# A change to a kernel

A Trainium2 kernel in raw Bass. Each change is traced through the code before it is run; then its result is given, and at the end why.

## The inputs

From the reference program:

~~~python
D_MODEL = 1024
BATCH = 1
SEQ = 128
DEPTH = 2
DEC_BATCH = 1
DEC_SEQ = 512
PAST_LEN = 128
GRID_W = 64
HEAD_DIM = 64
N_GROUPS = 4
GROUP_WIDTH = D_MODEL // N_GROUPS
N_HEADS = GROUP_WIDTH // HEAD_DIM
D_FF = ((8 * D_MODEL // 3 + 255) // 256) * 256
N_MOD = 9
GLA_RANK = 16
GLA_TAU = 16.0
CHUNK = 64
Q_BLOCK = 128
NA_KH = 8
NA_KW = 16
NA_QC = 16
NA_KCB = NA_QC + NA_KW
ROPE_BASE = 10000.0
EPS = 1e-6
SPLIT_SIZES = (GROUP_WIDTH,) * 4 + (2 * GLA_RANK,) + (GROUP_WIDTH,) * 3 + (GROUP_WIDTH,) * 4 + (2 * N_HEADS, 2 * N_HEADS) + (GROUP_WIDTH,) * 4
N_IN = sum(SPLIT_SIZES)
SPLIT_POINTS = tuple(int(s) for s in np.cumsum(SPLIT_SIZES)[:-1])
kernel_name = 'hybrid_diffusion_step'
~~~

The reference program's inputs, by name, type and shape:

~~~text
x_prompt: float32 [1, 128, 1024]
x_sample: float32 [1, 512, 1024]
cache_na_k: float32 [1, 2, 4, 128, 64]
cache_na_v: float32 [1, 2, 4, 128, 64]
state_gla: float32 [1, 2, 2, 4, 64, 64]
state_mlstm_C: float32 [1, 2, 2, 4, 64, 64]
state_mlstm_n: float32 [1, 2, 2, 4, 64]
state_mlstm_m: float32 [1, 2, 2, 4]
state_ret: float32 [1, 2, 2, 4, 64, 64]
c: float32 [1, 1024]
c_ctx: float32 [1024]
w_mod: float32 [2, 1024, 9216]
b_mod: float32 [2, 9216]
norm_w: float32 [2, 6, 1024]
ffn_w1: float32 [2, 2, 1024, 2816]
ffn_w3: float32 [2, 2, 1024, 2816]
ffn_w2: float32 [2, 2, 2816, 1024]
w_in: float32 [2, 1024, 3888]
w_out: float32 [2, 1024, 1024]
gla_w_a2: float32 [2, 2, 16, 256]
gla_b_a: float32 [2, 2, 256]
gla_norm_w: float32 [2, 64]
na_rpb: float32 [2, 4, 15, 31]
mlstm_b_i: float32 [2, 2, 4]
mlstm_b_f: float32 [2, 2, 4]
ret_decay: float32 [2, 2, 4]
ret_norm_w: float32 [2, 64]
~~~

## The kernel

This version passes the check below. Parts that the changes do not touch are left out, as marked.

~~~python
import concourse.bass as bass
from concourse import mybir
from contextlib import ExitStack
FP = mybir.dt.float32
FR = mybir.dt.float32r
ALU = mybir.AluOpType
ACT = mybir.ActivationFunctionType
AXX = mybir.AxisListType.X
P = 128
DM = 1024
KT = DM // P
SEQ, DEC = 128, 512
NTOK = SEQ + DEC
NT = NTOK // P
HALF = NTOK // 2
DEPTH = 2
FF = 2816
FT = FF // P
HD = 64
NH = 4
GW = NH * HD
EPS = 1e-6
BANK = 512
GF_T = FT // 2
SLOTS = 2
SLOT_W = 2 * DM
# ... lines 27 to 31 left out
MOD_U = 3 * KT // 2
U_FFN = (MOD_U, 0, 94)
GRP_U = (GF_T + MOD_U + KT, 0, GF_T + KT)
U_GATES = U_FFN[0] + 2 * GRP_U[0]
U_C = U_GATES + 1
U_A = U_C + 4
U_D = U_A + 4
U_B = U_D + 4
# ... lines 40 to 45 stand in the diff
                  ("anti", 2 * P), ("block", P), ("blockn", SW), ("diff", 2 * P), ("posrow", 2 * P),
                  ("poscol", 2), ("carry", NTOK)):
# ... lines 48 to 50 left out
PARAMS = {}
# ... lines 52 to 54 left out
    PARAMS[_name] = (_at, _w)
    _at += _w
PARAM_W = _at
def build(nc, I, O):
    ctx = ExitStack()
    with ctx:
        def sb(name, words):
            return ctx.enter_context(nc.sbuf_tensor(name, [P, words], FP))
        sems = []
        def sem(name):
            s = ctx.enter_context(nc.semaphore(name))
            sems.append(s)
            return s
        xT = sb("xT", KT * NTOK)[:, :].rearrange("p (k n) -> p k n", k=KT)
        raw = sb("raw", SLOTS * SLOT_W)
        const = sb("const", CONST_W)
        par = sb("par", PARAM_W)
        modS = sb("modS", 9 * KT * 2)[:, :].rearrange("p (m c) -> p m c", c=2)
        gs_all = sb("gs", 3 * KT * 2)[:, :].rearrange("p (s m c) -> p s m c", s=3, c=2)
        gg_all = sb("gg", 3 * KT * 2)[:, :].rearrange("p (s m c) -> p s m c", s=3, c=2)
        cond = sb("cond", KT * 2)[:, :].rearrange("p (m c) -> p m c", c=2)
        mrow = sb("mrow", 256)
        rstd = sb("rstd", NTOK)
        small = sb("small", 256)
        def split_sb(name, words):
# ... lines 80 to 86 stand in the diff
        a2 = nc.alloc_sbuf_tensor_at("hidden", [P, 2, GF_T * NTOK], FR, offset=arena_at)[:, :, :]\
            .rearrange("p s (k n) -> p s k n", k=GF_T)
        ps = ctx.enter_context(nc.psum_tensor("ps", [P, 8 * BANK], FP))
        def C(name, parts=P):
            a, w = CONSTS[name]
            return const[0:parts, a:a + w]
        def W(name, parts=P):
# ... lines 94 to 97 left out
        def tiles(ap, n):
            return ap.rearrange("p (t n) -> p t n", t=n)
        sqb = area(2 * GF_T * NTOK, NTOK)
        yT = tiles(area(ARENA_W - KT * NTOK, KT * NTOK), KT)
# ... lines 102 to 139 left out
        SB = [area(T0 + NTOK * i, NTOK) for i in (0, 1)]
        PT = area(T0 + 1280, NTOK)
        rpb = area(T0 + 1920, NH * 14 * HD)
        ident, ones = C("ident"), C("ones")
        causal = C("causal").rearrange("p (z i) -> p z i", z=2)
        anti = C("anti").rearrange("p (z i) -> p z i", z=2)
# ... lines 146 to 152 stand in the diff
        turn_begun = sem("turn_begun")
# ... lines 154 to 160 stand in the diff
        cat_hi = sem("cat_hi")
        cat_split = sem("cat_split")
# ... lines 163 to 166 left out
        unit_done = sem("unit_done")
        unit_evac = sem("unit_evac")
        par_loaded = sem("par_loaded")
        mod_ready = sem("mod_ready")
        sq_ready = sem("sq_ready")
        ss_done = sem("ss_done")
        rstd_ready = sem("rstd_ready")
        hmul_ready = sem("hmul_ready")
        h_ready = sem("h_ready")
# ... lines 176 to 215 left out
        na_e = sem("na_e")
        na_pt = sem("na_pt")
        na_ptc = sem("na_ptc")
# ... lines 219 to 221 left out
        cond_ready = sem("cond_ready")
        y_out = sem("y_out")
        UD = lambda n: n + 1 + SLOTS
# ... lines 225 to 231 stand in the diff
        Z = lambda g, z: g * 2 + z + 1
        HEADS = [(h // 2, h % 2) for h in range(NH)]
        order = lambda z: (1, 2, 3, 4) if z == 0 else (4, 3, 2, 1)
        def acc(base):
            return ps[:, base:base + 2 * BANK].rearrange("p (a n) -> p a n", a=2)[:, :, 0:HALF]
        def halves(ap):
            return ap.rearrange("p (a n) -> p a n", a=2)
# ... lines 239 to 245 stand in the diff
                sp.dma_start(const[:, :], I["const"]).then_inc(start, 16)
                sp.dma_start(xT, I["x"]).then_inc(start, 16)
                sp.dma_start(cond, I["cond"]).then_inc(start, 16)
                sp.wait_ge(start, 48)
            @block.scalar
            def _(act):
# ... lines 252 to 371 stand in the diff
                                                  k == 0, k == nk - 1)
# ... lines 373 to 402 stand in the diff
                            else:
                                with pe.Fori(0, GF_T // 2) as i:
                                    for u in range(2):
# ... lines 406 to 414 stand in the diff
                    def features(n, x=h2):
                        base = claim(n)
                        w = split_ap(n, KT * 256).rearrange("p s (k m c) -> p s k m c", k=KT, m=2)
                        for m in range(2):
                            last = feature_major(base + 2 * m * BANK, w[:, :, :, m], x)
                        last.then_inc(unit_done, 1)
                    def tokens(n):
                        base = claim(n)
# ... lines 423 to 428 left out
                        last.then_inc(unit_done, 1)
# ... lines 430 to 438 stand in the diff
                        for t in range(NT):
# ... lines 440 to 446 left out
                        def scores(t):
# ... lines 448 to 450 left out
                            if g == G_C:
                                for f, a in HEADS:
                                    row = z * 32 + 2 * f + a
# ... lines 454 to 486 left out
                    def concat(c):
                        pe.wait_ge(fin_ready, c)
                        for f in range(2):
                            for t in range(NT):
# ... lines 491 to 510 stand in the diff
                    tokens(U_C + 2)
                    tokens(U_C + 3)
                    pe.wait_ge(unit_evac, EV(U_C + 3))
# ... lines 514 to 520 left out
                    for z in range(2):
                        for f in range(2):
                            c = 7 * BANK + (z * 2 + f) * NT
                            for a in range(2):
                                row = z * 32 + 2 * f + a
# ... lines 526 to 541 left out
                    pe.wait_ge(unit_evac, EV(U_A + 3))
# ... lines 543 to 582 left out
                    pe.wait_ge(unit_evac, EV(U_B + 2))
# ... lines 584 to 586 left out
                    def na_scores(b):
                        t, h = b // NH, b % NH
                        f, a = HEADS[h]
                        if b >= 2:
                            pe.wait_ge(na_read, b - 1)
                        rows = slice(a * HD, (a + 1) * HD)
                        c = a * 2 * BANK
                        q = FM[rows, f, t * P:(t + 1) * P]
                        if t == 0:
                            last = mm(ps[:, c:c + P], q, FM[rows, 2 + f, 0:P], start=True, stop=True)
                        else:
# ... lines 598 to 612 stand in the diff
                        o = (6 + b % 2) * BANK
                        for j in range(n):
                            v = vb[:, 0, :] if t == 0 else vb[:, 1 + j, :] if j < NT - 1 else vc
                            last = mm(ps[:, o:o + HD], PT[:, j * P:(j + 1) * P], v[:, h * HD:(h + 1) * HD],
# ... lines 617 to 625 stand in the diff
                    pe.wait_ge(cat_split, KT)
                    for q in range(4):
# ... lines 628 to 634 stand in the diff
                    def fn(out, in_, f, **kw):
                        return act.activation(out, in_, f, **kw)
                    def ln_exp():
                        act.preload_act_table_set("natural_log_exp_and_others")
                    def norm(v, n0, per):
                        for k in range(KT):
                            if v % 2 == 0:
                                if v:
                                    act.wait_ge(x_ready, KT * (v // 2 - 1) + k + 1)
                                last = fn(yT[:, k, :], xT[:, k, :], ACT.Square)
# ... lines 645 to 651 stand in the diff
                        act.wait_ge(ss_done, v + 1)
                        fn(halves(rstd[:, :]), acc(0), ACT.Ln, scale=1.0 / DM, bias=eps)
# ... lines 654 to 674 stand in the diff
                            act.wait_ge(na_out, 32)
                            act.wait_ge(st_out, 6 * 16)
                            act.wait_ge(m_out, 16)
                        for grp in range(2):
                            n = U_FFN[s] + grp * GRP_U[s]
                            c = j * FT + grp * GF_T
                            hi = a2[:, 0].rearrange("p k n -> p (k n)")
                            if s == 0:
                                with act.Fori(0, GF_T) as i:
                                    one(n, i, hi[:, bass.ds(i * NTOK, NTOK)], c, 1)
                            else:
                                with act.Fori(0, GF_T // 2) as i:
                                    for u in range(2):
                                        one(n + u, i, hi[:, bass.ds(i * (2 * NTOK) + u * NTOK, NTOK)], c + u, 2)
                                one(n + GF_T - 1, 0, a2[:, 0, GF_T - 1, :], c + GF_T - 1, 0)
# ... lines 690 to 699 left out
                    def head_rstd(c):
# ... lines 701 to 704 left out
                        fn(small[:, 64:84], small[:, 64:84], ACT.Exp, scale=-0.5).then_inc(nrm_out, 1)
# ... lines 706 to 708 left out
                    def state_in(g, z):
# ... lines 710 to 712 left out
                        src = I["st_c"][l, z] if g == G_C else I["st_ad"][l, 0 if g == G_A else 1, z]
                        act.dma_start(Sin[:, order(z)[0], :, 0:w], src).then_inc(init_loaded, 16)
                    def state_out(g, z):
                        w = SW if g == G_C else P
# ... lines 717 to 729 stand in the diff
                    norm(1, U_GATES - KT, 1)
# ... lines 731 to 738 left out
                    act.dma_start(O["mm"][l], small[0:64, 0:1]).then_inc(m_out, 16)
# ... lines 740 to 742 left out
                    fn(GM[0:64, :], GM[0:64, :], ACT.Exp, scale=-1.0).then_inc(gate_exp, 1)
# ... lines 744 to 746 left out
                    fn(small[:, 24:44], ps[:, 7 * BANK:7 * BANK + 20], ACT.Copy).then_inc(gate_cols, 1)
                    for z in range(2):
                        for t in range(NT):
                            act.wait_ge(wl_done, z * NT + t + 1)
                            fn(WL[t % 2], WL[t % 2], ACT.Exp).then_inc(w_ready, 1)
# ... lines 752 to 755 left out
                    act.wait_ge(unit_evac, EV(U_C + 3))
                    fn(Oc, Oc, ACT.Sigmoid).then_inc(act_gate, 1)
                    concat(1)
                    act.dma_start(wa2[64:96, :], I["wa2"][l]).then_inc(wa2_loaded, 16)
# ... lines 760 to 811 left out
                    def probs(b):
                        n = P if b < NH else NTOK
                        act.wait_ge(na_max, b + 1)
                        fn(SB[b % 2][:, 0:n], SB[b % 2][:, 0:n], ACT.Exp, bias=small[:, 176 + b:177 + b],
                           accum_out=small[:, 200 + b:201 + b]).then_inc(na_e, 1)
                    def turned(b):
                        n = P if b < NH else NTOK
                        act.wait_ge(na_pt, b + 1)
# ... lines 820 to 824 left out
                        last.then_inc(na_ptc, 1)
# ... lines 826 to 832 left out
                    for c in range(4):
                        for f in range(2):
                            fn(h2[:, 0, CAT_K[c] + f, :], catP[c][:, f, :], ACT.Copy).then_inc(cat_hi, 1)
# ... lines 836 to 839 left out
                    norm(5, U_ALL - KT, 1)
                @block.vector
# ... lines 842 to 870 stand in the diff
                        V.scalar_tensor_tensor(gg_all[:, s], modS[:, m0 + 2 * KT:m0 + 3 * KT, :],
                                               1.0 if s == 1 else 0.5, g(2 * s + 1), ALU.mult, ALU.mult)
                        V.scalar_tensor_tensor(gs_all[:, s], modS[:, m0 + KT:m0 + 2 * KT, :], 1.0, g(2 * s),
# ... lines 874 to 900 stand in the diff
                        dve.drain()
# ... lines 902 to 906 left out
                    def ffn(s, j):
                        lo, hi = (a2[:, p].rearrange("p k n -> p (k n)") for p in (1, 0))
# ... lines 909 to 918 stand in the diff
                            if grp == 0:
                                last = V.tensor_copy(dst, acc(half(n)))
                            else:
                                last = V.tensor_tensor(dst, dst, acc(half(n)), ALU.add)
                            last.then_inc(unit_evac, 1)
                        y0 = ARENA_W - KT * NTOK
                        for grp in range(2):
                            n = U_FFN[s] + grp * GRP_U[s]
                            c = j * FT + grp * GF_T
                            q = MOD_U * (1 + grp)
                            if s == 0:
                                one(n, 0, slice(0, NTOK), c, 1)
                                mod_rows(n + 1, 0)
                                with dve.Fori(0, GF_T - 1) as i:
                                    mod_cols(n + 1, q, i)
                                    one(n + 2, i, bass.ds(i * NTOK + NTOK, NTOK), c + 1, 1)
                                    mod_rows(n + 3, i)
                                mod_cols(n + 2 * GF_T - 1, q + GF_T - 1)
                                mod_rows(n + 2 * GF_T, 0)
                                mod_cols(n + 2 * GF_T, q + GF_T)
                                n += GF_T + MOD_U
                            else:
                                with dve.Fori(0, GF_T // 2) as i:
                                    for u in range(2):
                                        one(n + u, i, bass.ds(i * (2 * NTOK) + u * NTOK, NTOK), c + u, 2)
                                one(n + GF_T - 1, 0, slice((GF_T - 1) * NTOK, GF_T * NTOK), c + GF_T - 1, 0)
                                n += GF_T
                            with dve.Fori(0, KT // 2) as i:
                                for u in range(2):
                                    down(n + u, i, arena[:, bass.ds(i * (2 * NTOK) + (y0 + u * NTOK), NTOK)], grp)
                    def evac_features(n, dst, scale=None):
                        dve.wait_ge(unit_done, UD(n))
# ... lines 951 to 965 left out
                    def scan_group(g, z, bmask, decay):
# ... lines 967 to 1021 left out
                        def output(t):
                            dve.wait_ge(o_done, R(g, z, t))
                            o = (6 + t % 2) * BANK
                            if g == G_C:
# ... lines 1026 to 1028 left out
                                else:
# ... lines 1030 to 1034 left out
                                    V.tensor_tensor(CT[:, t], CT[:, t], out, ALU.add).then_inc(ot_done, 1)
                            elif z == 0:
                                V.tensor_copy(OT[:, t, :], ps[:, o:o + GW]).then_inc(ot_done, 1)
# ... lines 1038 to 1045 left out
                    def head_norm(c, w, gate, centred):
# ... lines 1047 to 1059 left out
                        V.reduce_sum(small[:, 64:84], sq, axis=AXX).then_inc(nrm_in, 1)
# ... lines 1061 to 1064 left out
                        dve.drain()
                        dve.wait_ge(act_gate, c + 1)
# ... lines 1067 to 1079 stand in the diff
                    mod_cols(MOD_U - 1, MOD_U - 1)
                    dve.drain()
# ... lines 1082 to 1089 left out
                    dve.wait_ge(unit_done, UD(U_GATES))
# ... lines 1091 to 1096 left out
                    V.tensor_scalar(halves(GY[0:64, :]), acc(b0 + 2 * BANK)[0:64], gb[0:64, 1:2], None, ALU.add)\
                        .then_inc(unit_evac, 1)
                    dve.drain()
                    dve.sem_inc(gate_pre, 1)
# ... lines 1101 to 1303 left out
            def _(sp):
                sp.dma_start(O["y"], xT).then_inc(y_out, 16)
                sp.wait_ge(y_out, 16)
# ... lines 1307 to 1389 left out
        rows, cols = slice(a * HD, (a + 1) * HD), slice(a * HD, (a + 1) * HD)
# ... lines 1391 to 1408 left out
    I = {k: nc.dram_tensor("in_" + k, a.shape, FP, kind="ExternalInput").ap() for k, a in arrays.items()}
# ... lines 1410 to 1419 left out
    mm = np.stack([o["mm"][:, 0:NH, 0], o["mm"][:, 32:32 + NH, 0]], 1)[None]
# ... lines 1421 to 1424 left out
~~~

## The check

Each version is built for the chip and then run in the instruction-level simulator with its race detector on. The run must end, and the outputs must be finite and agree with the reference within bounds. A version can fail by a data race, a semaphore race, a deadlock, NaN or inf, wrong values, a read of memory that it has not written, or a refusal by the build. The simulator fills memory that was never written with NaN and refuses most reads of bytes that still belong to an earlier tile. The race detector takes semaphore waits and drains, with what follows from them, as order. Queue order serves between TensorE's matmuls and transposes, except in the row-tile case below; on another engine it does not order a compute instruction's write after an earlier compute instruction's read, whatever the distance. It also counts as data races, when nothing orders them, two engines on one PSUM bank and 32-partition quadrant, reads included; two matmuls from different row tiles of one tiling mode into one bank and quadrant; and two Pool instructions in which different Q7 cores both read or both write the same 16 partitions, the cores being counted from each operand's start partition. A wait on an engine's compute instruction covers its earlier compute instructions. Most reads of SBUF or PSUM bytes last written under another tensor's name are refused, padding included.

## Change 1, to the kernel above

~~~diff
--- before.py
+++ after.py
@@ -40,6 +40,11 @@
 U_OUT = U_B + 3
 U_ALL = U_FFN[2] + 2 * GRP_U[2]
 assert U_OUT + 4 == U_FFN[2] and U_ALL == 132
+MODS = set(range(MOD_U))
+for _g in range(2):
+    _n = U_FFN[0] + _g * GRP_U[0]
+    MODS |= {_n + 2 * _f + 1 for _f in range(GF_T)} | {_n + 2 * GF_T}
+SPLIT = [n for n in range(U_ALL) if n not in MODS]
 CONSTS = {}
 _at = 0
 for _name, _w in (("ident", P), ("ones", P), ("rope", NT * 2 * HD), ("namask", HD), ("causal", 2 * P),
@@ -80,7 +85,6 @@
             return ctx.enter_context(nc.sbuf_tensor(name, [P, 2, words], FR))
         h2 = split_sb("h2", KT * NTOK)[:, :, :].rearrange("p s (k n) -> p s k n", k=KT)
         w_split = [split_sb(f"wsplit{i}", SLOT_W) for i in range(SLOTS)]
-        cond2 = ctx.enter_context(nc.sbuf_tensor("cond2", [P, KT, 4], FR))
         ARENA_W = 20020
         arena_at = -(-nc.sbuf_base // 32) * 32
         arena = sb("arena", ARENA_W)
@@ -146,7 +150,6 @@
         rpb_loaded = sem("rpb_loaded")
         wa2_loaded = sem("wa2_loaded")
         loaded = [sem(f"slot{i}_loaded") for i in range(SLOTS)]
-        whi_done = sem("whi_done")
         pool_hi = sem("pool_hi")
         split_done = sem("split_done")
         mrow_ready = sem("mrow_ready")
@@ -154,7 +157,7 @@
         split_begun = sem("split_begun")
         mtr_done = sem("mtr_done")
         a_hi = sem("a_hi")
-        a_mul = sem("a_mul")
+        a_lo = sem("a_lo")
         acc_add = sem("acc_add")
         acc_ready = sem("acc_ready")
         h_hi = sem("h_hi")
@@ -225,7 +228,7 @@
         EV = lambda n: n + 1 + 2
         slot = lambda n: n % SLOTS
         use = lambda n: 16 * (n // SLOTS + 1)
-        SD = lambda n: n + 1 + 2
+        SD = lambda n: SPLIT.index(n) + 1
         half = lambda n: (n % 2) * 4 * BANK
         G_C, G_A, G_D = 0, 1, 2
         R = lambda g, z, t: (g * 2 + z) * NT + t + 1
@@ -239,7 +242,7 @@
         def slot_ap(n, words):
             return raw[:, slot(n) * SLOT_W:slot(n) * SLOT_W + words]
         def split_ap(n, words):
-            return w_split[slot(n)][:, :, 0:words]
+            return w_split[SPLIT.index(n) % SLOTS][:, :, 0:words]
         with nc.Block() as block:
             @block.sync
             def _(sp):
@@ -252,120 +255,130 @@
                 act.wait_ge(start, 48)
                 act.activation(cond, cond, ACT.Silu).then_inc(cond_ready, 1)
                 act.wait_ge(cond_ready, 1)
-                act.activation(cond2[:, :, 0:2], cond, ACT.Copy).then_inc(cond_ready, 1)
-            @block.vector
-            def _(dve):
-                dve.wait_ge(cond_ready, 2)
-                nc.vector.tensor_tensor(cond2[:, :, 2:4], cond, cond2[:, :, 0:2].bitcast(FP), ALU.subtract)
         with nc.Fori(0, DEPTH) as l:
             with nc.Block() as block:
                 @block.sync
                 def _(sp):
                     sp.dma_start(par[:, :], I["par"][l]).then_inc(par_loaded, 16)
-                    def load(n, i2, words, src):
-                        sp.wait_ge(split_done, i2 * 2 + (n + 1))
+                    def load(n, words, src, i=0, du=2, ds=2):
+                        if n - SLOTS in SPLIT:
+                            sp.wait_ge(split_done, i * ds + SD(n - SLOTS))
+                        else:
+                            sp.wait_ge(unit_done, i * du + UD(n - SLOTS))
                         sp.dma_start(slot_ap(n, words), src).then_inc(loaded[slot(n)], 16)
-                    def up(n, i2, row):
-                        load(n, i2, 2 * DM, I["w13"][l, row])
-                    def mod(n, i2, row):
-                        load(n, i2, KT * 256, I["w_mod"][l, row])
                     with sp.Fori(0, MOD_U // 2) as i:
                         for u in range(2):
-                            mod(u, i, i * 2 + u)
+                            load(u, SLOT_W, I["w_mod"][l, i * 2 + u], i)
                     for s, j in ((0, 0), (2, 1)):
                         for grp in range(2):
                             n = U_FFN[s] + grp * GRP_U[s]
                             f0 = j * FT + grp * GF_T
                             if s == 0:
-                                with sp.Fori(0, GF_T) as i:
-                                    up(n, i, i + f0)
-                                    mod(n + 1, i, i + MOD_U * (1 + grp))
-                                mod(n + 2 * GF_T, 0, MOD_U * (1 + grp) + GF_T)
+                                m0 = MOD_U * (1 + grp)
+                                load(n, SLOT_W, I["w13"][l, f0])
+                                load(n + 1, SLOT_W, I["w_mod"][l, m0])
+                                with sp.Fori(0, GF_T - 1) as i:
+                                    load(n + 2, SLOT_W, I["w13"][l, i + (f0 + 1)], i, ds=1)
+                                    load(n + 3, SLOT_W, I["w_mod"][l, i + (m0 + 1)], i)
+                                load(n + 2 * GF_T, SLOT_W, I["w_mod"][l, m0 + GF_T])
                                 n += GF_T + MOD_U
                             else:
                                 with sp.Fori(0, GF_T // 2) as i:
                                     for u in range(2):
-                                        up(n + u, i, i * 2 + (f0 + u))
-                                up(n + GF_T - 1, 0, f0 + GF_T - 1)
+                                        load(n + u, SLOT_W, I["w13"][l, i * 2 + (f0 + u)], i)
+                                load(n + GF_T - 1, SLOT_W, I["w13"][l, f0 + GF_T - 1])
                                 n += GF_T
-                            with sp.Fori(0, KT // 2) as i:
+                            d0 = (2 * j + grp) * KT
+                            for u in range(2):
+                                load(n + u, GF_T * P, I["w2"][l, d0 + u])
+                            with sp.Fori(0, KT // 2 - 1) as i:
                                 for u in range(2):
-                                    load(n + u, i, GF_T * P, I["w2"][l, i * 2 + ((2 * j + grp) * KT + u)])
+                                    load(n + 2 + u, GF_T * P, I["w2"][l, i * 2 + (d0 + 2 + u)], i)
                         if s == 0:
-                            load(U_GATES, 0, KT * 160, I["w_gates"][l])
+                            load(U_GATES, KT * 160, I["w_gates"][l])
                             for q in range(15):
-                                load(U_C + q, 0, KT * 256, I["w_in"][l, q])
+                                load(U_C + q, SLOT_W, I["w_in"][l, q])
                             for q in range(4):
-                                load(U_OUT + q, 0, KT * 256, I["w_out"][l, q])
+                                load(U_OUT + q, SLOT_W, I["w_out"][l, q])
                 @block.gpsimd
                 def _(pool):
-                    pool.wait_ge(split_done, SD(MOD_U - 1))
-                    def split(n, i2, words):
-                        pool.wait_ge(loaded[slot(n)], i2 * 16 + use(n))
-                        pool.wait_ge(unit_done, i2 * 2 + (n + 1))
+                    def split(n, words, i=0, du=2):
+                        pool.wait_ge(loaded[slot(n)], i * (8 * du) + use(n))
+                        k = SPLIT.index(n)
+                        if k >= SLOTS:
+                            pool.wait_ge(unit_done, i * du + UD(SPLIT[k - SLOTS]))
                         pool.sem_inc(split_begun, 1)
                         w, src = split_ap(n, words), slot_ap(n, words)
                         nc.gpsimd.tensor_scalar(w[:, 0], src, 1.0, 1.0, ALU.mult, ALU.mult).then_inc(pool_hi, 1)
-                        pool.wait_ge(pool_hi, i2 * 2 + (n + 1 - MOD_U))
+                        pool.wait_ge(pool_hi, i * 2 + (k + 1))
                         nc.gpsimd.tensor_tensor(w[:, 1], src, w[:, 0].bitcast(FP), ALU.subtract)\
                             .then_inc(split_done, 1)
                     for s in (0, 2):
+                        step = 2 if s == 0 else 1
                         for grp in range(2):
                             n = U_FFN[s] + grp * GRP_U[s]
-                            ups = GRP_U[s] - KT
-                            with pool.Fori(0, ups // 2) as i:
+                            for u in range(2):
+                                split(n + u * step, SLOT_W)
+                            with pool.Fori(0, (GF_T - 3) // 2) as i:
                                 for u in range(2):
-                                    split(n + u, i, SLOT_W)
-                            split(n + ups - 1, 0, SLOT_W)
-                            n += ups
-                            with pool.Fori(0, KT // 2) as i:
+                                    split(n + (2 + u) * step, SLOT_W, i, 2 * step)
+                            split(n + (GF_T - 1) * step, SLOT_W)
+                            n += GRP_U[s] - KT
+                            for u in range(2):
+                                split(n + u, GF_T * P)
+                            with pool.Fori(0, KT // 2 - 1) as i:
                                 for u in range(2):
-                                    split(n + u, i, GF_T * P)
+                                    split(n + 2 + u, GF_T * P, i)
                         if s == 0:
-                            split(U_GATES, 0, KT * 160)
+                            split(U_GATES, KT * 160)
                             for q in range(19):
-                                split(U_C + q, 0, SLOT_W)
+                                split(U_C + q, SLOT_W)
                 @block.tensor
                 def _(pe):
                     mm = pe.matmul
                     pe.sem_inc(unit_done, SLOTS)
-                    def claim(n, i2=0):
-                        pe.wait_ge(split_done, i2 * 2 + SD(n))
-                        pe.wait_ge(unit_evac, i2 * 2 + (n + 1))
+                    def claim(n, i=0, du=2):
+                        pe.wait_ge(split_done, i * 2 + SD(n))
+                        pe.wait_ge(unit_evac, i * du + (n + 1))
                         return half(n)
                     def three_pass(out, w, x, first, last):
                         mm(out, w[0], x[0], start=first, stop=False)
                         mm(out, w[0], x[1], start=False, stop=False)
                         return mm(out, w[1], x[0], start=False, stop=last)
-                    def mod(n, i2):
-                        base = claim(n, i2)
-                        w = split_ap(n, KT * 256).rearrange("p s (k c) -> p s k c", k=KT)
+                    def mod(n, i=0, du=2):
+                        pe.wait_ge(loaded[slot(n)], i * (8 * du) + use(n))
+                        pe.wait_ge(unit_evac, i * du + (n + 1))
+                        w = tiles(slot_ap(n, SLOT_W), KT)
                         for k in range(KT):
-                            for part in range(2):
-                                last = mm(ps[0:4, base:base + 256], cond2[:, k, :], w[:, part, k, :],
-                                          start=k == 0 and part == 0, stop=k == KT - 1 and part == 1)
+                            last = mm(ps[0:2, half(n):half(n) + 256], cond[:, k, :], w[:, k, :],
+                                      start=k == 0, stop=k == KT - 1)
                         last.then_inc(unit_done, 1)
-                    def mod_turn(n, q, i1=0):
-                        pe.wait_ge(mrow_ready, i1 + (q + 1))
+                    def mod_turn(n, q, i=0):
+                        pe.wait_ge(mrow_ready, i + (q + 1))
                         pe.sem_inc(turn_begun, 1)
                         for m in range(2):
-                            c = half(n) + BANK + 4 * m
-                            last = pe.transpose(ps[:, c:c + 4], mrow[0:4, m * P:(m + 1) * P], ident[0:4, 0:4])
+                            c = half(n) + BANK + 2 * m
+                            last = pe.transpose(ps[:, c:c + 2], mrow[0:2, m * P:(m + 1) * P], ident[0:2, 0:2])
                         last.then_inc(mtr_done, 1)
                     def sums(v, n):
                         pe.wait_ge(unit_evac, EV(n - 1))
-                        pe.wait_ge(acc_ready, v + 1)
-                        for a in range(2):
-                            last = mm(ps[:, a * BANK:a * BANK + HALF], ones, rstd[:, a * HALF:(a + 1) * HALF],
-                                      start=True, stop=True)
+                        if v % 2 == 0:
+                            for k in range(KT):
+                                pe.wait_ge(sq_ready, KT * v + k + 1)
+                                for a in range(2):
+                                    last = mm(ps[:, a * BANK:a * BANK + HALF], ones, yT[:, k, a * HALF:(a + 1) * HALF],
+                                              start=k == 0, stop=k == KT - 1)
+                        else:
+                            pe.wait_ge(acc_ready, v // 2 + 1)
+                            for a in range(2):
+                                last = mm(ps[:, a * BANK:a * BANK + HALF], ones, rstd[:, a * HALF:(a + 1) * HALF],
+                                          start=True, stop=True)
                         last.then_inc(ss_done, 1)
                         pe.wait_ge(rstd_ready, v + 1)
-                    def feature_major(base, w, x, cols=P, between=None, need=None):
+                    def feature_major(base, w, x, cols=P, between=None):
                         nk = w.shape[2]
                         for a in range(2):
                             for k in range(nk):
-                                if need and a == 0:
-                                    need(k)
                                 last = three_pass(ps[0:cols, base + a * BANK:base + a * BANK + HALF],
                                                   (w[:, 0, k, :], w[:, 1, k, :]),
                                                   [x[:, p, k, a * HALF:(a + 1) * HALF] for p in range(2)],
@@ -373,30 +386,46 @@
                             if a == 0 and between:
                                 between()
                         return last
-                    def up(n, i2, between=None, need=None):
-                        base = claim(n, i2)
-                        w = split_ap(n, 2 * DM).rearrange("p s (b k c) -> p s b k c", b=2, k=KT)
-                        feature_major(base, w[:, :, 0], h2, need=need)
+                    def first_products(s, base, blocks):
+                        for k in range(KT):
+                            pe.wait_ge(h_ready, KT * s + k + 1)
+                            for b, w in enumerate(blocks):
+                                for a in range(2):
+                                    c = base + (2 * b + a) * BANK
+                                    last = three_pass(ps[0:w.shape[3], c:c + HALF], (w[:, 0, k, :], w[:, 1, k, :]),
+                                                      [h2[:, p, k, a * HALF:(a + 1) * HALF] for p in range(2)],
+                                                      k == 0, k == KT - 1)
+                        last.then_inc(unit_done, 1)
+                    def up_weights(n):
+                        w = split_ap(n, SLOT_W).rearrange("p s (b k c) -> p s b k c", b=2, k=KT)
+                        return w[:, :, 0], w[:, :, 1]
+                    def up(n, i=0, du=2, between=None):
+                        base = claim(n, i, du)
+                        gate, value = up_weights(n)
+                        feature_major(base, gate, h2)
                         if between:
                             between()
-                        feature_major(base + 2 * BANK, w[:, :, 1], h2).then_inc(unit_done, 1)
-                    def down(n, i2, between=None):
-                        base = claim(n, i2)
+                        feature_major(base + 2 * BANK, value, h2).then_inc(unit_done, 1)
+                    def down(n, i=0, between=None):
+                        base = claim(n, i)
                         w = split_ap(n, GF_T * P).rearrange("p s (f c) -> p s f c", f=GF_T)
                         feature_major(base, w, a2, between=between).then_inc(unit_done, 1)
-                    def ffn(s):
-                        def h_tile(k):
-                            pe.wait_ge(h_ready, KT * s + k + 1)
+                    def ffn(s, j):
                         for grp in range(2):
                             n = U_FFN[s] + grp * GRP_U[s]
                             q = MOD_U * (1 + grp)
-                            up(n, 0, need=None if grp else h_tile)
+                            if grp:
+                                up(n)
+                            else:
+                                first_products(s, claim(n), up_weights(n))
                             if s == 0:
-                                mod(n + 1, 0)
-                                with pe.Fori(0, GF_T - 1) as i:
-                                    up(n + 2, i, lambda: mod_turn(n + 1, q, i))
-                                    mod(n + 3, i)
-                                mod(n + 2 * GF_T, 0)
+                                mod(n + 1)
+                                with pe.Fori(0, GF_T // 2) as i:
+                                    for u in range(2):
+                                        m = n + 1 + 2 * u
+                                        up(m + 1, i, 4, lambda: mod_turn(m, q + u, i * 2))
+                                        mod(m + 2, i, 4)
+                                mod(n + 2 * GF_T)
                                 mod_turn(n + 2 * GF_T - 1, q + GF_T - 1)
                                 n += GF_T + MOD_U
                                 turn = lambda: mod_turn(n - 1, q + GF_T)
@@ -406,9 +435,9 @@
                                         up(n + 1 + u, i)
                                 n += GF_T
                                 turn = None
-                            pe.wait_ge(unit_evac, EV(n - 1) - (s == 0))
-                            down(n, 0, turn)
-                            down(n + 1, 0)
+                            pe.wait_ge(a_lo, 1 + j * FT + (grp + 1) * GF_T)
+                            down(n, between=turn)
+                            down(n + 1)
                             with pe.Fori(0, KT // 2 - 1) as i:
                                 for u in range(2):
                                     down(n + 2 + u, i)
@@ -430,9 +459,7 @@
                     def gates():
                         base = claim(U_GATES)
                         w = split_ap(U_GATES, KT * 160).rearrange("p s (k c) -> p s k c", k=KT)
-                        feature_major(base, w[:, :, :, 0:96], h2, 96)
-                        feature_major(base + 2 * BANK, w[:, :, :, 96:160], h2, 64)\
-                            .then_inc(unit_done, 1)
+                        first_products(1, base, (w[:, :, :, 0:96], w[:, :, :, 96:160]))
                     def tr(col, src, rows=P):
                         return pe.transpose(ps[:, col:col + rows], src, ident[0:rows, 0:rows])
                     def scan_group(g, z, k2, q2, qi, kt, v, vw):
@@ -491,20 +518,18 @@
                                 last = tr((f * NT + t) * P, OT[:, t, f * P:(f + 1) * P])
                         last.then_inc(cat_t, 1)
                         pe.wait_ge(cat_done, c)
-                    mod(0, 0)
-                    mod(1, 0)
+                    mod(0)
+                    mod(1)
                     mod_turn(0, 0)
                     with pe.Fori(0, MOD_U // 2 - 1) as i:
-                        mod(2, i)
-                        mod_turn(1, 1, i * 2)
-                        mod(3, i)
-                        mod_turn(2, 2, i * 2)
+                        for u in range(2):
+                            mod(2 + u, i)
+                            mod_turn(1 + u, 1 + u, i * 2)
                     mod_turn(MOD_U - 1, MOD_U - 1)
                     sums(0, U_FFN[0])
-                    ffn(0)
+                    ffn(0, 0)
                     sums(1, U_GATES)
                     sums(2, U_GATES)
-                    pe.wait_ge(h_ready, KT * 2)
                     gates()
                     features(U_C)
                     features(U_C + 1)
@@ -598,15 +623,16 @@
                             mm(ps[:, c:c + DEC], q, FM[rows, 2 + f, P:NTOK], start=True, stop=True)
                             last = mm(ps[:, c + BANK:c + BANK + P], q, kc[rows, f, :], start=True, stop=True)
                         last.then_inc(na_s, 1)
+                    def na_turn(b):
+                        pe.wait_ge(na_e, b + 1)
+                        if b:
+                            pe.wait_ge(na_ptc, b)
+                        for j in range(1 if b < NH else NT):
+                            last = tr(4 * BANK + j * P, SB[b % 2][:, j * P:(j + 1) * P])
+                        last.then_inc(na_pt, 1)
                     def na_values(b):
                         t, h = b // NH, b % NH
                         n = 1 if t == 0 else NT
-                        pe.wait_ge(na_e, b + 1)
-                        if b:
-                            pe.wait_ge(na_ptc, b)
-                        for j in range(n):
-                            last = tr(4 * BANK + j * P, SB[b % 2][:, j * P:(j + 1) * P])
-                        last.then_inc(na_pt, 1)
                         pe.wait_ge(na_ptc, b + 1)
                         if b >= 2:
                             pe.wait_ge(na_oc, b - 1)
@@ -617,9 +643,11 @@
                                       start=j == 0, stop=j == n - 1)
                         last.then_inc(na_o, 1)
                     na_scores(0)
+                    na_scores(1)
                     for b in range(NT * NH):
-                        if b + 1 < NT * NH:
-                            na_scores(b + 1)
+                        na_turn(b)
+                        if b + 2 < NT * NH:
+                            na_scores(b + 2)
                         na_values(b)
                     pe.wait_ge(na_oc, NT * NH)
                     concat(4)
@@ -628,7 +656,7 @@
                         features(U_OUT + q)
                     sums(3, U_FFN[2])
                     sums(4, U_FFN[2])
-                    ffn(2)
+                    ffn(2, 1)
                     sums(5, U_ALL)
                 @block.scalar
                 def _(act):
@@ -645,7 +673,7 @@
                             else:
                                 act.wait_ge(unit_evac, EV(n0 + k // per))
                                 if k:
-                                    act.wait_ge(acc_add, KT * v + k)
+                                    act.wait_ge(acc_add, KT * (v // 2) + k)
                                 last = fn(sqb, yT[:, k, :], ACT.Square)
                             last.then_inc(sq_ready, 1)
                         ln_exp()
@@ -654,21 +682,18 @@
                         act.drain()
                         fn(rstd[:, :], rstd[:, :], ACT.Exp, scale=-0.5).then_inc(rstd_ready, 1)
                     def modulate(s):
-                        act.wait_ge(mod_ready, s + 1)
                         for k in range(KT):
                             act.wait_ge(hmul_ready, KT * s + k + 1)
                             for c, cols in enumerate((slice(0, SEQ), slice(SEQ, NTOK))):
-                                fn(yT[:, k, cols], yT[:, k, cols], ACT.Identity,
-                                   bias=modS[:, 3 * KT * s + k, c:c + 1], scale=gs_all[:, s, k, c:c + 1])
-                            act.drain()
-                            fn(h2[:, 0, k, :], yT[:, k, :], ACT.Copy).then_inc(h_hi, 1)
+                                last = fn(h2[:, 0, k, cols], yT[:, k, cols], ACT.Identity,
+                                          bias=modS[:, 3 * KT * s + k, c:c + 1])
+                            last.then_inc(h_hi, 1)
                     def ffn(s, j):
                         def one(n, i2, f, count, per):
-                            if per != 1:
-                                act.wait_ge(unit_evac, i2 * 2 + EV(n - 1))
+                            act.wait_ge(a_lo, i2 * per + (count + 1))
                             act.wait_ge(unit_done, i2 * 2 + UD(n))
                             fn(halves(rstd[:, :]), acc(half(n)), ACT.Silu).then_inc(silu_done, 1)
-                            act.wait_ge(a_mul, i2 * per + (count + 1))
+                            act.wait_ge(unit_evac, i2 * 2 + EV(n))
                             fn(f, rstd[:, :], ACT.Copy).then_inc(a_hi, 1)
                         act.preload_act_table_set("silu_and_others")
                         if s:
@@ -717,13 +742,6 @@
                         act.wait_ge(t_done, R(g, z, 0))
                         act.dma_start((O["mc"], O["gla"], O["ret"])[g][l, z], Tst[:, 0, :, 0:w]).then_inc(st_out, 16)
                     eps = small[:, 255:256]
-                    def mod_hi(n, i2):
-                        act.wait_ge(loaded[slot(n)], i2 * 16 + use(n))
-                        act.wait_ge(unit_done, i2 * 2 + (n + 1))
-                        fn(split_ap(n, SLOT_W)[:, 0], slot_ap(n, SLOT_W), ACT.Copy).then_inc(whi_done, 1)
-                    with act.Fori(0, MOD_U // 2) as i:
-                        for u in range(2):
-                            mod_hi(u, i)
                     norm(0, 0, 1)
                     modulate(0)
                     ffn(0, 0)
@@ -842,29 +860,21 @@
                 def _(dve):
                     V = nc.vector
                     dve.sem_inc(unit_evac, 2)
-                    dve.sem_inc(split_done, 2)
+                    dve.sem_inc(a_lo, 1)
                     V.memset(small[:, 0:255], 0.0)
                     V.memset(small[:, 255:256], EPS)
                     dve.wait_ge(par_loaded, 16)
                     bmod = W("bmod")
                     normw = tiles(W("normw"), 6)
-                    def mod_lo(n, i2):
-                        dve.wait_ge(whi_done, i2 * 2 + (n + 1))
-                        w = split_ap(n, SLOT_W)
-                        V.tensor_tensor(w[:, 1], slot_ap(n, SLOT_W), w[:, 0].bitcast(FP), ALU.subtract)\
-                            .then_inc(split_done, 1)
                     def mod_rows(n, i2):
                         dve.wait_ge(unit_done, i2 * 2 + UD(n))
-                        V.tensor_copy(mrow[0:4, :], ps[0:4, half(n):half(n) + 256]).then_inc(mrow_ready, 1)
+                        V.tensor_copy(mrow[0:2, :], ps[0:2, half(n):half(n) + 256]).then_inc(mrow_ready, 1)
                     def mod_cols(n, q, i1=0):
                         dve.wait_ge(mtr_done, i1 + (q + 1))
                         m = i1 * 2 + 2 * q
-                        t = tiles(ps[:, half(n) + BANK:half(n) + BANK + 8], 2)
-                        out = modS[:, bass.ds(m, 2), :]
-                        V.tensor_tensor(out, t[:, :, 0:2], par[:, bass.ds(m + PARAMS["bmod"][0], 2)]
-                                        .unsqueeze(2).to_broadcast([P, 2, 2]), ALU.add)
-                        dve.drain()
-                        V.tensor_tensor(out, out, t[:, :, 2:4], ALU.add).then_inc(unit_evac, 1)
+                        V.tensor_tensor(modS[:, bass.ds(m, 2), :], tiles(ps[:, half(n) + BANK:half(n) + BANK + 4], 2),
+                                        par[:, bass.ds(m + PARAMS["bmod"][0], 2)]
+                                        .unsqueeze(2).to_broadcast([P, 2, 2]), ALU.add).then_inc(unit_evac, 1)
                     def mod_scales(s):
                         m0 = 3 * KT * s
                         g = lambda i: normw[:, i, :].unsqueeze(2).to_broadcast([P, KT, 2])
@@ -874,27 +884,36 @@
                                                ALU.add, ALU.mult).then_inc(mod_ready, 1)
                     def sum_squares(v):
                         for k in range(KT):
-                            dve.wait_ge(sq_ready, KT * v + k + 1)
-                            sq = sqb if v % 2 else yT[:, k, :]
+                            dve.wait_ge(sq_ready, KT * (2 * v + 1) + k + 1)
                             if k == 0:
-                                last = V.tensor_copy(rstd[:, :], sq)
+                                last = V.tensor_copy(rstd[:, :], sqb)
                             else:
                                 dve.wait_ge(acc_add, KT * v + k)
-                                last = V.tensor_tensor(rstd[:, :], rstd[:, :], sq, ALU.add)
+                                last = V.tensor_tensor(rstd[:, :], rstd[:, :], sqb, ALU.add)
                             last.then_inc(acc_add, 1)
                         dve.wait_ge(acc_add, KT * (v + 1))
                         dve.sem_inc(acc_ready, 1)
                     def norm_in(s):
-                        sum_squares(2 * s)
+                        dve.wait_ge(mod_ready, s + 1)
                         dve.wait_ge(rstd_ready, 2 * s + 1)
-                        for k in range(KT):
-                            V.tensor_tensor(yT[:, k, :], xT[:, k, :], rstd[:, :], ALU.mult).then_inc(hmul_ready, 1)
-                        for k in range(KT):
-                            dve.wait_ge(h_hi, KT * s + k + 1)
-                            V.tensor_tensor(h2[:, 1, k, :], yT[:, k, :], h2[:, 0, k, :].bitcast(FP), ALU.subtract)\
-                                .then_inc(h_ready, 1)
+                        parts = tuple(enumerate((slice(0, SEQ), slice(SEQ, NTOK))))
+                        for k in range(KT + 2):
+                            if k < KT:
+                                for c, cols in parts:
+                                    last = V.scalar_tensor_tensor(yT[:, k, cols], xT[:, k, cols],
+                                                                  gs_all[:, s, k, c:c + 1], rstd[:, cols],
+                                                                  ALU.mult, ALU.mult)
+                                last.then_inc(hmul_ready, 1)
+                            if k >= 2:
+                                m = k - 2
+                                dve.wait_ge(h_hi, KT * s + m + 1)
+                                for c, cols in parts:
+                                    last = V.scalar_tensor_tensor(h2[:, 1, m, cols], yT[:, m, cols],
+                                                                  modS[:, 3 * KT * s + m, c:c + 1],
+                                                                  h2[:, 0, m, cols].bitcast(FP), ALU.add, ALU.subtract)
+                                last.then_inc(h_ready, 1)
                     def norm_out(s):
-                        sum_squares(2 * s + 1)
+                        sum_squares(s)
                         dve.wait_ge(rstd_ready, 2 * s + 2)
                         for k in range(KT):
                             V.tensor_tensor(yT[:, k, :], yT[:, k, :], rstd[:, :], ALU.mult)
@@ -909,10 +928,10 @@
                         def one(n, i2, at, count, per):
                             dve.wait_ge(silu_done, i2 * per + (count + 1))
                             V.tensor_tensor(halves(rstd[:, :]), halves(rstd[:, :]), acc(half(n) + 2 * BANK), ALU.mult)\
-                                .then_inc(a_mul, 1)
+                                .then_inc(unit_evac, 1)
                             dve.wait_ge(a_hi, i2 * per + (count + 1))
                             V.tensor_tensor(lo[:, at], rstd[:, :], hi[:, at].bitcast(FP), ALU.subtract)\
-                                .then_inc(unit_evac, 1)
+                                .then_inc(a_lo, 1)
                         def down(n, i2, dst, grp):
                             dve.wait_ge(unit_done, i2 * 2 + UD(n))
                             dst = dst.rearrange("p (a n) -> p a n", a=2)
@@ -1067,13 +1086,10 @@
                         V.tensor_tensor(OTh, OTh, gate.rearrange("p (a e) -> p a e", e=HD), ALU.mult)\
                             .then_inc(fin_ready, 1)
                     Tq = area(T0, 1280).rearrange("p (a e) -> p a e", e=HD)
-                    mod_lo(0, 0)
-                    mod_lo(1, 0)
                     mod_rows(0, 0)
                     with dve.Fori(0, MOD_U // 2 - 1) as i:
                         for u in range(2):
                             mod_cols(u, u, i * 2)
-                            mod_lo(2 + u, i)
                             mod_rows(1 + u, i)
                     mod_cols(MOD_U - 2, MOD_U - 2)
                     mod_rows(MOD_U - 1, 0)
~~~

### Trace

1. Hunks in order.
 - MODS and SPLIT list the units that skip or take the hi/lo split.
 - `cond2` and `whi_done` go; `a_mul` becomes `a_lo`.
 - `SD` and `split_ap` count by `SPLIT.index`.
 - First block: only the Silu of `cond` stays.
 - SP: `load` waits on `split_done` or `unit_done`.
 - Pool: `split` skips mod units.
 - PE: `mod` is fp32 straight from `raw`, `mod_turn` is 2 columns wide, even `sums` read yT, `first_products` is new, and ups and mods go two pairs per trip.
 - PE attention: `na_turn` is taken out and `na_scores` runs two ahead.
 - ACT: `norm`, `modulate`, `one`; `mod_hi` goes.
 - DVE: `mod_rows`, `mod_cols`, `sum_squares`, `norm_in`, `one`; `mod_lo` goes.

2. Unit numbers. MOD_U=12, GF_T=11, KT=8. Group 0: ups 12,14..32, mods 13..33 and 34, downs 35..42. Group 1: ups 43..63, mods 44..64 and 65, downs 66..73. Gates 74. SPLIT indices: 12→0, 32→10, 35→11, 42→18, 43→19, 63→29, 66→30, 73→37, 74→38, 94→58.

3. SP loads. `load(0)` waits `unit_done` ≥ UD(-2)=1, met by `pe.sem_inc(unit_done, SLOTS)`. Trip i=1 waits 3, unit 0 done. Load 12 waits UD(10). The loop's load 14+2i waits `split_done` ≥ i+1, the split of 12+2i; at i=9 it is unit 32 waiting for 10, unit 30's split. Load 15+2i waits UD(13)+2i. Load 34 waits SD(32)=11. Loads 35 and 36 follow mods 33 and 34, so they wait on `unit_done`; 37 waits SD(35)=12. Loads 43 and 44 wait on splits 41 and 42. Each slot has one DMA in flight, so a `loaded` count cannot be met by another transfer.

4. Pool. `split(12)` and `split(14)` have k=0,1 and no reader before them in this layer. Loop: units 16+4i and 18+4i, four trips, up to 30; then 32. The loaded wait adds 32 per trip, two loads of slot 0. The reuse wait at 16 is UD(12), plus 4 per trip. Unit 35 waits UD(30), 36 waits UD(32), 37 waits UD(35). Unit 43 waits UD(41), and 63 (k=29) waits UD(59). `pool_hi` ≥ 2i+k+1 matches. In s=2 the step is 1 and du is 2, giving 16 per trip. w_split parity stays fixed as the index grows by 2.

5. PE loop for s=0: i=0 gives up 14, turn 13, mod 15, up 16, turn 15, mod 17; i=4 gives up 30, turn 29, mod 31, up 32, turn 31, mod 33. Then mod 34 and turn 33. The turn index q+u+2i ends at q+9, then q+10 and q+11. Up 14 uses index 1, up 16 index 0, matching Pool. mod's loaded wait grows by 32 per trip for two loads.

6. Could raw be overwritten under a mod matmul? The next load there waits for its `unit_done`. Operands are `cond[:, k, :]` ([128,2] fp32) and raw fp32, of one dtype, 256 columns in one bank. `cond` is written by the Silu, followed by `act.wait_ge(cond_ready, 1)` and the block end. `mrow[0:2]` is written before the [2,128] transposes; 2 columns at 2m match `tiles(..., 2)` as (m, c). Closed.

7. PSUM. Mod 13 uses bank 4, its turn bank 5, up 14 banks 0–3. Mod 34 writes bank 0 after EV(32), its turn bank 1, while down 35 is in banks 4–5; down 36 claims 37=EV(34). Group 1 up 43 claims EV(41), mod 44 claims EV(42). No bank has an unordered second engine.

8. `unit_evac` now fires at the multiply, before lo. Are all PSUM reads done? Silu read the gate banks before `silu_done`, which the multiply waits on; the multiply reads the others. ACT waits EV(n)+2i, exactly this multiply, before the hi copy; `a_hi` then leads DVE to lo. The next Silu overwrites rstd only after `a_lo` ≥ count+1. Counts: `a_lo` starts at 1; group 1's first Silu waits 12, after 11 lo writes; s=2 starts at 23.

9. Down products no longer wait on evac for the hidden tiles. They wait `a_lo` ≥ 1+11=12, 23, 34, 45, the lo of the last up each time. Hi is covered because DVE waited `a_hi`. Group 1's hi writes wait UD(43), after all group 0 downs: the Trainium skill on TensorE says matmuls complete in program order.

10. Norm sums. `sq_ready` grows by 8 per norm. PE waits 8v+k+1 for v=0,2,4; DVE waits 8(2s+1)+k+1 for v=1,3,5. `acc_add` is 8s+k on both sides, and `acc_ready` v//2+1 is 1,2,3. The two halves interleave over k in banks 0 and 1, separate zero regions.

11. Is rstd free when norm 2's Ln writes it? `ss_done` needs all squares, those need `x_ready` from DVE, issued after its rstd multiplies. Is eps ready for norm 0, now that DVE is out of that sum? `sums(0)` waits EV(11), a DVE increment after the memset. Closed. DVE rewrites yT only after `rstd_ready`, hence after PE's reads.

12. `norm_in`. gs_all is a same-engine read-after-write; the Trainium skill on VectorE warns that the DRAIN does not make one safe. `dve.wait_ge(mod_ready, s + 1)` is on the increment of the gs_all write. `mod_scales(s)` already had to precede: the old `norm_in` needed `h_hi`, behind the same count on ACT. modS is written earlier still.

13. Trips: k=0,1 multiply only; k=2 multiplies tile 2 and finishes tile 0; k=8,9 finish 6 and 7. ACT needs only `hmul_ready` of that tile, so no cycle. yT's read in lo is ordered by `hmul_ready`→`h_hi`. Values: hi = y+shift rounded, lo = (y+shift)−hi, y = x·gs·rstd. The same function as before. ACT's modS read is covered by `hmul_ready`.

14. `first_products`: four groups in four banks, start at k=0 each. For gates, `w.shape[3]` is 96 and 64. It waits h_ready through KT*(s+1), so the removed gates wait is replaced. Banks 0–1 from the sums are free after `rstd_ready`.

15. Attention order becomes S0 S1 T0 S2 V0 T1 S3 V1. S(b+2) reuses the banks of b after `na_read` ≥ b+1. SB[b%2] is rewritten for b+2 only from those scores, and T(b) precedes S(b+2) on PE. The DVE lines are left out, but only S(b+2) against V(b) has swapped. V(b) reads PT, whose next copy waits `na_pt` of T(b+1), after V(b). Banks: scores 0–1 or 2–3 by row tile, turns 4–5, values 6–7. S(b+2) cannot block, since T(b) already needed `na_e`, downstream of the read of b.

16. cond2 was 128 bytes per partition, so the arena's 32-byte alignment holds. DVE's norm_out copy into rstd follows its lo reads through `a_lo`→PE→`unit_done`.

17. No fault found. The riskiest new access is the hidden-tile read in the downs after the early `unit_evac`; `pe.wait_ge(a_lo, 1 + j * FT + (grp + 1) * GF_T)` closes it. Next is Ln's eps, closed by EV(11). Some risk remains in left-out lines. The forecast is a pass.

Verdict before the run: it passes the check (chance of passing: 85 in 100).

### Result

The version passed the check.

## Why change 1 passed

A near version failed with a data race:

~~~text
RaceCondition: Single-core race (core 0)
READ(gs) without proper synchronization with prior op WRITE(gs) which is DVE instruction #28, but this READ is only synchronized with DVE instructions through #26.
Prior Instruction I-7748 : DVE TensorScalarPtr out=[dt.float32@gs_set:[[48, 128], [1, 16]]] in=[dt.float32@modS_set+16:[[144, 128], [1, 16]], 1, dt.float32@par_set+72:[[779, 128], [1, 8], [0, 2]]] op0=AluOpType.add reverse0=False op1=AluOpType.mult reverse1=False apply_transpose=False is_tensor_scalar_addr=False is_scalar_tensor_tensor=True is_tensor_tensor_scan=False negate_second_output=False  update:S[mod_ready]++1
[cut]
~~~

From that version to this one:

~~~diff
--- before.py
+++ after.py
@@ -895,4 +895,5 @@
                         dve.sem_inc(acc_ready, 1)
                     def norm_in(s):
+                        dve.wait_ge(mod_ready, s + 1)
                         dve.wait_ge(rstd_ready, 2 * s + 1)
                         parts = tuple(enumerate((slice(0, SEQ), slice(SEQ, NTOK))))
~~~

The delicate point is the move of `gs_all` into the Vector engine's own stream. Before the change ACT applied it, behind `act.wait_ge(mod_ready, s + 1)` in `modulate`. That wait is removed, and `norm_in` now reads `gs_all[:, s, k, c:c + 1]` as the pointer scalar of `scalar_tensor_tensor`. The writer is the last instruction of `mod_scales`, which ends in `.then_inc(mod_ready, 1)`. `dve.wait_ge(mod_ready, s + 1)` at the head of `norm_in` restores the order.

The near version lacks only that line. Its message names I-7748, the write of `gs_set` that updates `mod_ready`; the input `modS_set+16` fits s=0. The read was synchronized with DVE instructions only through #26, while the write is #28. The reader is cut from the message; likely it is the first multiply of `norm_in`. `rstd_ready` did not help, since ACT's norm no longer depends on that late DVE write.

The rule is the checker's, shown by the message: DVE queue order does not order this read after the write. The Trainium skill on VectorE supports it for adjacent instructions, where a per-partition scalar just produced was read stale. It also measured that one intervening DVE op or a semaphore removes this. Whether the near version reads stale values on a chip was not run.

The trace in hindsight. The forecast was right. Step 12 decided it: it found the new DVE read of `gs_all`, the writer, and the wait on `mod_ready`, exactly the line whose absence fails. The last step ranked the `a_lo` wait and the Ln eps above this read, though the near version failed here. Step 11 (order of `x_ready` after the rstd multiplies), step 15 (DVE attention lines) and the norm_out remark in step 16 rested partly on left-out lines. The pass settles these doubts for the simulator only.

To carry over. When a multiply by a computed per-partition scale moves from ScalarE into the Vector engine that computed the scale, check that a Vector wait on the producer's semaphore, or an explicit Vector drain after the producer, replaces the removed ScalarE wait.
